# A change to a kernel

A Trainium2 kernel in Tile. Each change is traced through the code before it is run; then its result is given, and at the end why.

## The inputs

From the reference program:

~~~python
D_MODEL = 1024
BATCH = 1
SEQ = 2048
DEPTH = 1
HEAD_DIM = 64
A_Q_HEADS = 8
A_KV_HEADS = 2
A_WINDOW = 128
B_GROUPS = ((128, 1), (512, 4), (2048, 16))
B_HEADS_PER_GROUP = 8
A_WIDTH = A_Q_HEADS * HEAD_DIM
B_WIDTH = B_HEADS_PER_GROUP * HEAD_DIM
N_BRANCHES = 2
N_BUCKETS = 32
MAX_DISTANCE = 1024
REL_HEADS = A_Q_HEADS + len(B_GROUPS) * B_HEADS_PER_GROUP
PROJ_SIZES = (A_WIDTH, A_KV_HEADS * HEAD_DIM, A_KV_HEADS * HEAD_DIM,
              len(B_GROUPS) * B_WIDTH, len(B_GROUPS) * B_WIDTH, len(B_GROUPS) * B_WIDTH,
              A_WIDTH, B_WIDTH, N_BRANCHES * D_MODEL)
IN_WIDTH = sum(PROJ_SIZES)
EPS = 1e-6
NEG_INF = -1e30
kernel_name = "hybrid_gated_window_dilated_attention_block"
_drawn_inputs = setup_inputs
def setup_inputs(seed: int = 0) -> dict:
    key = jax.random.key(seed)
    ks = jax.random.split(key, 16)
    f32 = jnp.float32
    x = jax.random.normal(ks[0], (BATCH, SEQ, D_MODEL), f32)
    norm_gain = 1.0 + 0.02 * jax.random.normal(ks[1], (DEPTH, D_MODEL), f32)
    w_in = jax.random.normal(ks[2], (DEPTH, D_MODEL, IN_WIDTH), f32) * D_MODEL ** -0.5
    q_norm_a = 1.0 + 0.02 * jax.random.normal(ks[3], (DEPTH, HEAD_DIM), f32)
    k_norm_a = 1.0 + 0.02 * jax.random.normal(ks[4], (DEPTH, HEAD_DIM), f32)
    q_norm_b = 1.0 + 0.02 * jax.random.normal(ks[5], (DEPTH, HEAD_DIM), f32)
    k_norm_b = 1.0 + 0.02 * jax.random.normal(ks[6], (DEPTH, HEAD_DIM), f32)
    sink_a = 0.5 * jax.random.normal(ks[7], (DEPTH, A_Q_HEADS), f32)
    rel_bias = 0.5 * jax.random.normal(ks[8], (N_BUCKETS, REL_HEADS), f32)
    w_branch_a = jax.random.normal(ks[9], (DEPTH, A_WIDTH, D_MODEL), f32) * A_WIDTH ** -0.5
    w_branch_b = jax.random.normal(ks[10], (DEPTH, B_WIDTH, D_MODEL), f32) * B_WIDTH ** -0.5
    b_merge = 0.1 * jax.random.normal(ks[11], (DEPTH, N_BRANCHES, D_MODEL), f32)
    w_out = jax.random.normal(ks[12], (DEPTH, D_MODEL, D_MODEL), f32) * D_MODEL ** -0.5
    return {"x": x, "norm_gain": norm_gain, "w_in": w_in, "q_norm_a": q_norm_a,
            "k_norm_a": k_norm_a, "q_norm_b": q_norm_b, "k_norm_b": k_norm_b,
            "sink_a": sink_a, "rel_bias": rel_bias, "w_branch_a": w_branch_a,
            "w_branch_b": w_branch_b, "b_merge": b_merge, "w_out": w_out}
def setup_inputs(seed=0):
    import zlib
    import numpy as np
    out = dict(_drawn_inputs(seed))
    spreads = {}
    factors = {'norm_gain': 8.0,
     'q_norm_a': 8.0,
     'k_norm_a': 8.0,
     'q_norm_b': 8.0,
     'k_norm_b': 8.0,
     'sink_a': 8.0,
     'rel_bias': 3.027,
     'b_merge': 8.0}
    for name, (base, spread) in spreads.items():
        noise = np.random.default_rng([zlib.crc32(name.encode()), seed]).standard_normal(out[name].shape)
        drawn = base * np.exp(spread * noise) if base else spread * noise
        out[name] = jnp.asarray(drawn.astype(out[name].dtype))
    for name, factor in factors.items():
        out[name] = (out[name] * factor).astype(out[name].dtype)
    return out
~~~

## The kernel

This version passes the check below. Parts that the changes do not touch are left out, as marked.

~~~python
from contextlib import ExitStack
import heapq
import numpy as np
import concourse.bass as bass
import concourse.tile as tile
from concourse import mybir
from concourse.masks import make_identity
F32 = mybir.dt.float32
F16 = mybir.dt.float16
I32 = mybir.dt.int32
AF = mybir.ActivationFunctionType
OP = mybir.AluOpType
# ... lines 13 to 15 left out
S = 2048
D = 1024
NT = S // 128
NCH = D // 128
# ... lines 20 to 26 left out
SE = S + 256
NG = 12
def unit_order():
    us = [("A", 0, 0)]
    for p in range(4):
        us.append(("B", p, 1))
        if p == 0:
            us.append(("A", 1, 0))
        us.append(("B", p, 2))
        us.append(("B", p, 0))
    return us
UNITS = unit_order()
NU = len(UNITS)
NPAIR = 8 * NU
# ... lines 41 to 47 left out
B_MERGE = (-0.037, 0.133, 0.333, 0.507, 0.665, 0.991)
Y_PART = (-0.02, 0.571, 0.797, 0.981, 1.031)
GATE = (-0.062, 0.084, 0.255)
W_STEP = (0.1, 0.6, 1.9, 0.445, 4.186, 0.117, 0.301)
W_MAX = (3.542, 3.596)
# ... lines 53 to 73 stand in the diff
PT_BUFS = 4
N_BIAS_A = 384
N_BIAS_B = 256
def block_kernel(tc, x, w_units, w_gate, w_mrg, w_out, w_bra, w_brk, gain, qkg, sink, bias_a, bias_b, b_merge, out):
    nc = tc.nc
    V = nc.vector
    A = nc.scalar
    G = nc.gpsimd
    T = nc.tensor
    es = ExitStack()
    cst = es.enter_context(tc.tile_pool(name="cst", bufs=1))
    xs = ExitStack()
    xp = xs.enter_context(tc.tile_pool(name="xp", bufs=1, side="right"))
    wps = ExitStack()
    wp = wps.enter_context(tc.tile_pool(name="wp", bufs=2, side="right"))
    sm = es.enter_context(tc.tile_pool(name="sm", bufs=4))
    us = es.enter_context(tc.tile_pool(name="us", bufs=1))
    ubuf = us.tile([128, 192], F32, name="ubuf")
# ... lines 92 to 95 left out
    dr = es.enter_context(tc.tile_pool(name="dr", bufs=1, space=DRAM))
    done = set()
# ... lines 98 to 101 left out
    XH = xp.tile([128, NCH, SE], F16, name="XH")
    XL = xp.tile([128, NCH, SE], F16, name="XL")
    gp2, gi2 = [], []
# ... lines 105 to 116 left out
    wtiles = {}
# ... lines 118 to 120 left out
    def split_tiles(u):
        wfull[u] = [wp.tile([128, 3584], F16, name=f"w{k}") for k in "hl"]
        return [t[:, :3072].rearrange("p (a b) -> p a b", b=384) for t in wfull[u]]
    def w_load(u, parts=(0, 1, 2, 3)):
# ... lines 125 to 131 left out
    def norm_sum(sq, n=4):
        if held[0]:
            return None
        held[0] = held[1]
        ps = norm_bank[0]()
        T.matmul(ps[:, 0:n], lhsT=ones[:], rhs=sq, start=True, stop=True)
        return ps[:, 0:n]
# ... lines 139 to 151 left out
    def w_square(u, i):
        raw = wtiles[u][0]
        if i == 0:
            wtiles[u] += split_tiles(u) + [sm.tile([128, 4], F32, name="wsq")]
# ... lines 156 to 159 left out
        ps = norm_sum(wtiles[u][3][:])
        if ps is None:
            return False
        wtiles[u][3] = ps
    def w_pow(u):
        raw, wh, wl, ps = wtiles[u]
        s, inv = norm_pow(ps)
        wtiles[u] = [raw, s, inv, wh, wl]
    def w_hi(u, i):
# ... lines 169 to 172 left out
    def w_lo(u, i):
# ... lines 174 to 189 left out
    def rs_guess(a, n):
        y = sm.tile([128, 10], F32, name="rs_y")
        A.activation(y[:, :n], a, AF.Ln)
        A.activation(y[:, :n], y[:, :n], AF.Exp, scale=-0.5)
        return y[:, :n]
    def rs_newton(a, yv, r, n, pool):
        t = sm.tile([128, 10], F32, name="rs_t")
        tv = t[:, :n]
        if pool:
            G.tensor_tensor(tv, yv, yv, OP.mult)
            G.tensor_tensor(tv, tv, a, OP.mult)
            G.tensor_scalar(tv, tv, -0.5, 1.5, OP.mult, OP.add)
            G.tensor_tensor(r, tv, yv, OP.mult)
        else:
            V.tensor_tensor(tv, yv, yv, OP.mult)
            V.scalar_tensor_tensor(tv, tv, -0.5, a, OP.mult, OP.mult)
            V.scalar_tensor_tensor(r, tv, 1.5, yv, OP.add, OP.mult)
# ... lines 207 to 214 left out
    gp = gps.enter_context(tc.tile_pool(name="gp", bufs=1, side="right"))
# ... lines 216 to 222 left out
    def tproj(ps, wh, wl, c0, q, nch=NCH, XHt=XH, XLt=XL, ch0=0):
        for f in tproj_list(ps, wh, wl, c0, q, nch, XHt, XLt, ch0):
            f()
    def tproj_list(ps, wh, wl, c0, q, nch=NCH, XHt=XH, XLt=XL, ch0=0):
        n = 3 * nch
        ts = slice(512 * q, 512 * q + 512)
        out = []
        for ch in range(ch0, ch0 + nch):
            for w, xx in ((wh, XHt), (wh, XLt), (wl, XHt)):
                i = len(out)
                out.append(lambda w=w, xx=xx, ch=ch, i=i: T.matmul(
                    ps[:], lhsT=w[:, ch, c0:c0 + 128], rhs=xx[:, ch, ts], start=(i == 0), stop=(i == n - 1)))
        return out
    gw = {}
    def g_load(c, raw=None):
        if raw is None:
            raw = sp0.tile([128, NCH, 128], F32, name="graw", bufs=2)[:]
        nc.sync.dma_start(out=raw, in_=w_gate[c])
        gw[c] = [raw]
    def g_square(c):
        gh = sp0.tile([128, NCH, 128], F16, name="gh", bufs=2)
        gl = sp0.tile([128, NCH, 128], F16, name="gl", bufs=2)
        sq = sm.tile([128, 1], F32, name="gsq")
# ... lines 246 to 255 stand in the diff
        ih = ucol()
        V.tensor_scalar(ih[:], inv[:], 0.5 / SX, gp2[0][:], OP.mult, OP.mult)
        gw[c] = (gh, gl, ih, raw, s)
    def g_hi(c):
        gh, gl, ih, raw, s = gw[c]
        A.activation(gh[:], raw, AF.Copy, scale=s[:])
    def g_lo(c):
        gh, gl, ih, raw, s = gw[c]
# ... lines 264 to 273 stand in the diff
            th.append(gp.tile([128, 512], F32, name="yo", bufs=3))
            if m is None:
                A.activation(th[0][:], ps[:], AF.Tanh, scale=ih[:])
            else:
                i = 8 * (m % 2) + m // 2
                A.activation(th[0][:], ps[:], AF.Tanh, bias=bmh[:, i:i + 1], scale=ih[:])
        def gate():
            if m is None:
                V.scalar_tensor_tensor(th[0][:], th[0][:], 1.0, ps[:], OP.add, OP.mult)
            else:
                V.tensor_scalar(th[0][:], th[0][:], 1.0, None, OP.add)
        def store():
            d = gtd[c][:] if m is None else mgd[m % 2, m // 2]
            nc.sync.dma_start(out=d[:, 512 * q:512 * q + 512], in_=th[0][:])
            done.add(("gt", c, q))
        return tanh, gate, store
    heap, seq = [], [0]
    def at(t, f, *args):
        seq[0] += 1
        heapq.heappush(heap, (t, seq[0], f, args))
    now = [0.0]
    def until(t):
        while heap and heap[0][0] <= t:
            now[0], _, f, args = heapq.heappop(heap)
            f(*args)
    def chain(steps):
        steps = sorted(steps, key=lambda e: e[0])
        done = [0]
        def go(k):
            if done[0] < k or steps[k][1](*steps[k][2:]) is False:
                at(now[0] + .04, go, k)
            else:
                done[0] = k + 1
        for k, e in enumerate(steps):
            at(e[0], go, k)
    st = ExitStack()
    sp0 = st.enter_context(tc.tile_pool(name="sp0", bufs=1))
# ... lines 311 to 316 left out
    xts, xss, xps = {}, {}, {}
    def x_load(t):
        xts[t] = sp0.tile([128, D], F32, name="xt", bufs=XT_BUFS)
        nc.sync.dma_start(out=xts[t][:], in_=x[128 * t:128 * t + 128, :])
    def small_loads():
        nc.sync.dma_start(out=qg[:], in_=qkg.broadcast_to([128, 4, HD]))
        nc.sync.dma_start(out=snk[:], in_=sink.broadcast_to([128, 8]))
        nc.sync.dma_start(out=bmt[:], in_=b_merge)
# ... lines 325 to 331 stand in the diff
        if t == g[0]:
            xss[g] = [sm.tile([128, 4], F32, name="xss")]
        jk = sp0.tile([128, D], F16, name="jk")
        A.activation(jk[:], xts[t][:], AF.Square, accum_out=xss[g][0][:, t - g[0]:t - g[0] + 1])
# ... lines 336 to 346 stand in the diff
    gb = sp0.tile([128, D], F32, name="gb")
    def gain_load():
        nc.sync.dma_start(out=gb[:], in_=gain.broadcast_to([128, D]))
    def gain_scale():
# ... lines 351 to 357 stand in the diff
        V.tensor_scalar(gi2[0][:], s[:], 2.0 ** -14, None, OP.mult)
    def x_turn(t, h):
        xps[t, h] = ps = s_p.tile([128, 4, 128], F32, name="s")
        for c in range(4):
            cc = 4 * h + c
            T.transpose(ps[:, c, :], xts[t][:, 128 * cc:128 * cc + 128], idf[:])
    def x_hi(t, h):
        A.activation(XH[:, 4 * h:4 * h + 4, 128 * t:128 * t + 128], xps[t, h][:], AF.Copy)
    def x_lo(t, h):
        ts = slice(128 * t, 128 * t + 128)
        V.tensor_tensor(XL[:, 4 * h:4 * h + 4, ts], xps[t, h][:], XH[:, 4 * h:4 * h + 4, ts], OP.subtract)
        done.add(("x", t, h))
    def x_again(t, X):
        G.tensor_copy(X[:, :, S + 128 * t:S + 128 * t + 128], X[:, :, 128 * t:128 * t + 128])
    def head_gain(b):
        g = cst.tile([128, HD], F32, name=f"g{b}")
        V.scalar_tensor_tensor(g[:], qg[:, 2 * b, :], -(HD ** -0.5), qg[:, 2 * b + 1, :], OP.mult, OP.mult)
        m = sm.tile([128, 1], F32, name="gm")
        V.tensor_reduce(m[:], g[:], AX.X, OP.max, apply_absolute_value=True)
        s, i = pow2(m[:], f"g{b}")
        V.tensor_scalar(g[:], g[:], s[:], 2.0 ** -14, OP.mult, OP.mult)
        isig = ucol()
        nsig = ucol()
        V.tensor_scalar(isig[:], i[:], 2.0 ** -8, None, OP.mult)
        V.tensor_scalar(nsig[:], s[:], -(2.0 ** 8), None, OP.mult)
# ... lines 383 to 445 stand in the diff
    wk = main.enter_context(tc.tile_pool(name="wk", bufs=2, reuse_waits="tile"))
    bp = main.enter_context(tc.tile_pool(name="bp", bufs=1, reuse_waits="tile"))
    def xclass(X, g, r):
        return X[:].rearrange("p c (j d) -> p c d j", d=DIL[g])[:, :, r, :]
    class Unit:
        def __init__(self, u):
            self.kind, self.idx, self.g = UNITS[u]
            self.u = u
            assert ("w", u) in done
            self.wh, self.wl = wtiles[u][3:5]
            if self.kind == "A":
                self.nq, self.nk, self.nv = 4, 1, 1
                self.d, self.n = 1, NT
            else:
                self.nq, self.nk, self.nv = 2, 2, 2
                self.d = DIL[self.g]
                self.n = S // self.d // 128
            self.br = 0 if self.kind == "A" else 1
            self.shift = self.kind == "B" and self.n > 1
            self.v, self.kq, self.t, self.done = {}, {}, {}, {}
            if self.kind == "A" or self.g == 0:
                self.nm = us.tile([128, NT, self.nq], F32, name=f"nm{self.kind}", bufs=2)
# ... lines 468 to 477 left out
        def bias_load(self):
            big = self.u % 2 == 0
# ... lines 480 to 491 left out
    class Pair:
        def __init__(self, un, subsets):
            self.un, self.subsets = un, subsets
            self.nh = un.nq + un.nk
            self.ps, self.vt = {}, {}
        def matmuls(self, i):
# ... lines 498 to 500 left out
            for a, b, aligned in ((0, 128, True), (128, 384, False)) if un.shift else ((0, 384, True),):
                h, lo = subset(0, un.g, r, c, aligned), subset(1, un.g, r, c, aligned)
# ... lines 503 to 509 left out
        def plan(self, e):
# ... lines 511 to 513 left out
            steps = (self.square, self.stats, self.newton, self.scale, self.gain, self.hi, self.lo, self.swap, self.turn)
# ... lines 515 to 563 left out
        def hi(self):
            n = 2 * self.nh
            self.q = self.rw[:, :n * HD].rearrange("p (s h e) -> p s h e", s=2, e=HD)
            A.activation(self.sp[:, :, :self.nh, 0, :], self.q, AF.Copy)
        def lo(self):
            sp, nh = self.sp, self.nh
            V.tensor_tensor(sp[:, :, :nh, 1, :], self.q, sp[:, :, :nh, 0, :], OP.subtract)
# ... lines 571 to 583 left out
        def __init__(self, un, r, i, h0):
            self.un, self.r, self.i, self.h0 = un, r, i, h0
            n = un.n
            self.p0 = 0
            if un.kind == "A":
                cs = [c for c in (i - 1, i, i + 1) if 0 <= c < n]
                self.keys = [((0, c), 0, 128) for c in cs]
                self.b0 = 128 * (cs[0] - i + 1)
            elif n == 1:
                cs = [0]
                self.keys = [((r, 0), 0, 128)]
                self.b0 = 64
            else:
                cs = [i, (i + 1) % n]
                self.keys = [((r, i), 0 if i else 64, 128), ((r, (i + 1) % n), 0, 128 if i + 1 < n else 64)]
                self.b0 = self.p0 = 0 if i else 64
            self.segs = [(r, c) for c in cs]
            self.W = sum(b - a for _, a, b in self.keys)
            self.width = 128 * len(cs)
# ... lines 603 to 656 left out
        def hi(self):
            n = 2 * len(self.segs)
            self.sp = wk.tile([128, 1536], F16, name="p2", bufs=3)[:, :256 * n]
            A.activation(self.sp[:, :128 * n], self.pr, AF.Copy, scale=PSC)
        def lo(self):
            n = 2 * len(self.segs)
            V.scalar_tensor_tensor(self.sp[:, 128 * n:], self.pr, PSC, self.sp[:, :128 * n], OP.mult, OP.subtract)
# ... lines 664 to 710 left out
        def __init__(self, chunk, q, y):
            self.chunk, self.q, self.y = chunk, q, y
# ... lines 713 to 832 left out
        A.activation(v, v, AF.Square, accum_out=psq[:, 2 * k + half:2 * k + half + 1])
# ... lines 834 to 847 left out
        ps = pj_p.tile([128, 512], F32, name="pj")
# ... lines 849 to 852 left out
    for u in range(NU + 1):
        t = 8 * u
        steps = [(t + W_STEP[i], w_load, u + 1, (2 * i, 2 * i + 1)) for i in range(2)]
# ... lines 856 to 873 left out
    while t < NPAIR or heap or any(k >= t for k in fill):
        u, j = divmod(t, 8)
        steps = [(f, args) for f, *args in fill.pop(t, [])]
        if u < NU:
# ... lines 878 to 886 left out
            new = [(r, b) for r, c in subs for b in ([c - 1] if c else []) + ([c] if c == un.n - 1 else [])]
            items = [Item(un, r, b, h0) for r, b in new for h0 in ((0, 2) if un.kind == "A" else (0,))]
# ... lines 889 to 897 left out
        pos = t
        for share, f, i, args in streams:
            until(pos)
            if args is None:
                mm, after = f(i), ()
            else:
                mm, after = f(*args)
            for k, m in enumerate(mm):
                until(pos + share * k / len(mm))
                m()
            pos += share
            for k, a in enumerate(after):
                at(pos + GATE[k], a)
        until(t + .999)
        t += 1
    main.close()
    gps.close()
    PROD = (("A11", 0), ("S1", 2), ("A12", 1), ("S2", 0), ("S4", 2), ("S3", 0), ("A22", 0))
    MM, MM1 = 2.59, 1.335
    tl = ExitStack()
    ps_p = tl.enter_context(tc.tile_pool(name="fps", bufs=8, space=PSUM, reuse_waits="tile"))
    held[1] = False
    norm_bank[0] = lambda: ps_p.tile([128, 512], F32, name="fps")
    tp = tl.enter_context(tc.tile_pool(name="tp", bufs=6, reuse_waits="tile"))
# ... lines 922 to 930 stand in the diff
        return tp.tile([128, 512], F32, name="r2", bufs=3)
# ... lines 932 to 938 stand in the diff
    ysg, yig, msc, bnd, i_o = (ucol() for _ in range(5))
    def y_scale():
        m = sm.tile([128, 1], F32, name="ym")
        V.tensor_reduce(m[:], ymx[:, 8:32], AX.X, OP.max)
        V.tensor_tensor(m[:], m[:], m[:], OP.mult)
        return m
    def y_scales(ps):
        s, _ = norm_pow(ps)
# ... lines 947 to 955 left out
    def s_build(q, ch):
        a, b = slice(512 * q, 512 * q + 512), slice(1024 + 512 * q, 1536 + 512 * q)
        h11, l11, h12, l12 = XH[:, ch, a], XL[:, ch, a], XH[:, 4 + ch, a], XL[:, 4 + ch, a]
        h21, l21, h22, l22 = XH[:, ch, b], XL[:, ch, b], XH[:, 4 + ch, b], XL[:, 4 + ch, b]
        r = {}
# ... lines 961 to 983 stand in the diff
        if f[0] == "S":
            return (SH, SL)[lo][q][:, SJ[f], ch, :]
        c, t0 = ch + 4 * (f != "A11"), 512 * q + 1024 * (f == "A22")
        return X[:, c, t0:t0 + 512]
    def w_sums(b11, b12, b21, b22, like, tile):
        t = [like(tile()), b12] + [like(tile()) for _ in range(2)]
        def f1():
            V.tensor_tensor(t[0], b12, b11, OP.subtract)
        def f2():
            V.tensor_tensor(t[1], b22, b12, OP.subtract)
        def f3():
            V.tensor_tensor(t[2], t[1], b11, OP.add)
        def f4():
            V.tensor_tensor(t[3], b21, t[2], OP.subtract)
        return (b11, t[0], b21, t[2], b22, t[1], t[3]), (f1, f2, f3, f4)
    def forms(srcs, hi, lo, scale, i):
        A.activation(hi(i), srcs[i], AF.Copy, scale=scale)
    def w_ready(dc, b, n):
        u = NU + dc
        def square(i):
            raw = wtiles[u][0]
            if i == 0:
                wtiles[u].append(sm.tile([128, 4], F32, name="wsq"))
            A.activation(t2()[:].rearrange("p (c n) -> p c n", c=2), raw[:, 2 * i:2 * i + 2, :256], AF.Square,
                         accum_out=wtiles[u][1][:, i:i + 1])
        def total():
            wtiles[u].append(norm_sum(wtiles[u][1][:]))
        def power():
            raw, _, ps = wtiles[u]
            s, inv = norm_pow(ps)
            wtiles[u] = [raw, s, inv]
            wtiles[u, "im"] = im = ucol()
            V.tensor_scalar(im[:], inv[:], 0.5 / SX, gp2[0][:], OP.mult, OP.mult)
        at(b, w_load, u)
        for i in range(4):
            at(b + 6.8 + 1.3 * i, square, i)
        at(n, total)
        at(n + .6, power)
    def s_prep(dc, b):
        u = NU + dc
# ... lines 1024 to 1030 stand in the diff
                                lambda t: t[:].rearrange("p (c n) -> p c n", c=4), t4)
            wtiles[u, "forms"] = wh, wl
            r.extend((s, srcs, sums, wh, wl))
        def hi(i):
            s, srcs, _, wh, _ = r
            A.activation(wh[:, i], srcs[i], AF.Copy, scale=s[:])
        def lo(i):
            s, srcs, _, wh, wl = r
            V.scalar_tensor_tensor(wl[:, i], srcs[i], s[:], wh[:, i], OP.mult, OP.subtract)
# ... lines 1040 to 1042 left out
        for k, i in enumerate((0, 1, 2, 3, 4, 5, 6)):
            at(b + .3 + WS * k, hi, i)
            at(b + 1.1 + WS * k, lo, i)
    def std_prep(dc, b):
        u = NU + dc
        def part(i, k):
            if (u, "n") not in wtiles:
                wtiles[u, "n"] = 1
                wtiles[u] += split_tiles(u)
            (w_hi, w_lo)[k](u, i)
        for i in range(4):
            at(b + 1.2 * i, part, i, 0)
            at(b + 1.0 + 1.2 * i, part, i, 1)
# ... lines 1056 to 1061 left out
    class Std:
        def __init__(self, dc, k, q):
            self.dc, self.k, self.q, self.n, self.mm_us = dc, k, q, 1, 5.18
        def mm(self, i):
            w = wtiles[NU + self.dc]
            self.ps = bank()
            return tproj_list(self.ps, w[3], w[4], 128 * self.k, self.q)
        def after(self, i):
            t = t2()
            m_gate(t[:], self.ps[:], self.dc, self.k, std_im(self.dc), 512 * self.q, .2)
    class Seven:
        def mm(self, i):
# ... lines 1074 to 1077 left out
        def after(self, i):
# ... lines 1079 to 1096 left out
        def sum(self, j, b):
            r = self.r[j]
            self.add(r, b)
            self.out(j, r, 1.0)
        def scale(self):
            return 1.0
        def add(self, r, b):
            at(now[0] + .2, lambda: V.tensor_tensor(r[:], b[:], r[:], OP.add))
    class GateS(Seven):
        n, mm_us = 7, MM
        def __init__(self, dc, q):
            self.dc, self.q, self.b, self.r = dc, q, {}, {}
# ... lines 1109 to 1125 left out
    class SiluS(GateS):
        def __init__(self, g, q):
            super().__init__(8 + g, q)
            self.c0 = 2 + 2 * g
            self.y = {}
        def load(self, n, t0):
            self.y[n, t0] = y = t3p.tile([128, 512], F32, name="yr", bufs=4)
            nc.sync.dma_start(out=y[:], in_=ytd[self.c0 + n, :, t0:t0 + 512])
        def mm(self, i):
# ... lines 1135 to 1140 left out
        def add(self, r, b):
            at(now[0] + .2, lambda: V.scalar_tensor_tensor(r[:], b[:], self.scale(), r[:], OP.mult, OP.add))
        def silu(self, src, n, t0, d, own):
            im = wtiles[NU + self.dc, "im"]
            c, k = self.c0 + n, 4 * (self.c0 + n) + t0 // 512
            y, th = self.y[n, t0], t2()
# ... lines 1147 to 1165 left out
    pos = [0.0]
    def emit(g, i):
        until(pos[0])
        mm = g.mm(i)
        us = g.mm_us
# ... lines 1171 to 1178 left out
    def late():
        if pending:
            emit(*pending.pop(0))
    def run(g):
        emit(g, 0)
        if g.n == 1:
            late()
            return
        emit(g, 1)
        late()
        emit(g, 2)
        emit(g, 3)
        late()
        emit(g, 4)
        pending.extend(((g, 5), (g, 6)))
    def run_g(g):
        emit(g, 0)
        late()
        if g.n == 1:
            return
        for i in range(1, 6):
            emit(g, i)
        pending.append((g, 6))
    def flush():
        while pending:
            pos[0] += .3
# ... lines 1205 to 1228 stand in the diff
    at(first + GR * Y_AT + 5, lambda: y_scales(ym[1]))
    wbd = dr.tile([2, 2, 128, 7168], F16, name="wbd")
    wod = dr.tile([128, 7, 2, 4, 512], F16, name="wod")
    def piece(j, m, b):
        raw, r = [], []
        k, c = divmod(j, 2)
        sc = sb if j < 4 else so
        def tile():
            return t3p.tile([128, 256], F32, name="pc", bufs=7)
        def load():
            for h in range(2):
                for n in range(2):
                    t = tile()
                    cs = slice(512 * n + 256 * m, 512 * n + 256 * m + 256)
                    src = w_brk[k, h, c, :, cs] if j < 4 else w_out[n, :, 4 * h + j - 4, 256 * m:256 * m + 256]
                    nc.sync.dma_start(out=t[:], in_=src)
                    raw.append(t[:])
        def sums():
            r.append(w_sums(*raw, lambda t: t[:], tile))
        def place(x, i):
            return (XH, XL)[x][:, i, S:SE]
# ... lines 1250 to 1254 left out
        def hi(i):
            A.activation(place(0, i), r[0][0][i], AF.Copy, scale=sc[:])
        def lo(i):
            V.scalar_tensor_tensor(place(1, i), r[0][0][i], sc[:], place(0, i), OP.mult, OP.subtract)
# ... lines 1259 to 1262 left out
        for i in range(7):
            at(b + .9 + PS * i, hi, i)
            at(b + 1.9 + PS * i, lo, i)
        for a, e in ((0, 4), (4, 7)):
            for x in range(2):
                at(b + 1.9 + PS * (e - 1) + 1.0 + .1 * x, store, x, a, e)
    for j in range(16):
        piece(j // 2, j % 2, first + 2 * GR * P_AT[j][0] + P_AT[j][1])
    WB = [None, None]
    def wbf(k, x):
        return WB[k][x][:, :7168].rearrange("p (f c m n) -> p f c m n", f=7, c=2, m=4)
    def wb_load(k):
        if WB[k] is None:
            WB[k] = [big(x) for x in "hl"]
# ... lines 1277 to 1297 stand in the diff
    def y_build(s, k, b, b0=None):
        r = {}
        def load():
            r[0] = y = [WB[k][h][:, 7168:].bitcast(F32).rearrange("p (c t) -> p c t", c=4) for h in range(2)]
            for h in range(2):
                t0 = 128 * s + 1024 * h
                nc.sync.dma_start(out=y[h], in_=ytd[4 * k:4 * k + 4, :, t0:t0 + 128].rearrange("c p t -> p c t"))
        def sums(n):
            if n == 0:
                y = r[0]
                a11, a12, a21, a22 = y[0][:, 0:2], y[0][:, 2:4], y[1][:, 0:2], y[1][:, 2:4]
                u, v = (t2()[:].rearrange("p (s c n) -> p s c n", s=2, c=2) for _ in range(2))
                r[1] = (a11, u[:, 0], a12, u[:, 1], v[:, 1], v[:, 0], a22)
                r[2] = ((u[:, 0], a21, a22, OP.add), (u[:, 1], u[:, 0], a11, OP.subtract),
                        (v[:, 1], a12, u[:, 1], OP.subtract), (v[:, 0], a11, a21, OP.subtract))
            o, a, b, op = r[2][n]
            V.tensor_tensor(o, a, b, op)
        def hi(i):
            yf[s, k, i] = f = yp.tile([128, 2, 2, 128], F16, name=f"y{k}")
            A.activation(f[:, 0], r[1][i], AF.Copy, scale=ysg[:])
        def lo(i):
            f = yf[s, k, i]
            V.scalar_tensor_tensor(f[:, 1], r[1][i], ysg[:], f[:, 0], OP.mult, OP.subtract)
        at(b if b0 is None else b0, load)
        for n in range(4):
            at(b + Y_S + .4 * n, sums, n)
        for n, i in enumerate((0, 1, 2, 3, 4, 5, 6)):
            at(b + Y_S + .9 + .7 * n, hi, i)
            at(b + Y_S + 1.7 + .7 * n, lo, i)
    y_build(0, 0, pos[0])
    y_build(0, 1, pos[0] + 8.0, pos[0] + .01)
# ... lines 1329 to 1338 stand in the diff
    xs.close()
    rt = ExitStack()
    rp = rt.enter_context(tc.tile_pool(name="rp", bufs=1, side="right", reuse_waits="tile"))
    WO = rp.tile([128, 7, 2, 4, 512], F16, name="WO")
    def wo_load(i):
        nc.sync.dma_start(out=WO[:, i], in_=wod[:, i])
    def g_tiles(s, k):
        for h in range(2):
            for d in range(2):
                gt[s, k, h, d] = t = rp.tile([128, 4, 128], F32, name="g", bufs=16)
                t0 = 128 * s + 1024 * h
                nc.sync.dma_start(out=t[:], in_=mgd[k, 4 * d:4 * d + 4, :, t0:t0 + 128].rearrange("c p t -> p c t"))
    class Branch(Seven):
        n, mm_us = 7, MM1
        def __init__(self, s, k):
            self.s, self.k, self.b, self.r = s, k, {}, {}
# ... lines 1355 to 1382 left out
    def m_build(s, b):
# ... lines 1384 to 1393 left out
        def hi(i):
            mf[s, i] = f = rp.tile([128, 2, 4, 128], F16, name="mf", bufs=8)
            A.activation(f[:, 0], r[1][i], AF.Copy, scale=msc[:])
        def lo(i):
            f = mf[s, i]
            V.scalar_tensor_tensor(f[:, 1], r[1][i], msc[:], f[:, 0], OP.mult, OP.subtract)
# ... lines 1400 to 1405 left out
    class Out(Seven):
        n, mm_us = 7, MM
        def __init__(self, s):
            self.s, self.b, self.r, self.x = s, {}, {}, {}
        def load(self, hn):
            for h, n in hn:
                self.x[h, n] = t = rp.tile([128, 512], F32, name="xr", bufs=6)
                t0 = 128 * self.s + 1024 * h
# ... lines 1414 to 1498 left out
    w_mrg = np.stack([
        _rows(np.concatenate([w[:, 6400 + 128 * c:6528 + 128 * c], w[:, 7424 + 128 * c:7552 + 128 * c]], axis=1))
        for c in range(8)] + [_rows(w[:, 5632 + 256 * c:5888 + 256 * c]) for c in range(3)])
# ... lines 1502 to 1518 left out
    arrays, args = {}, []
# ... lines 1520 to 1528 left out
~~~

## The check

Each version is built for the chip and then run in the instruction-level simulator with its race detector on. The run must end, and the outputs must be finite and agree with the reference within bounds. A version can fail by a data race, a semaphore race, a deadlock, NaN or inf, wrong values, a read of memory that it has not written, or a refusal by the build. The simulator fills memory that was never written with NaN and refuses most reads of bytes that still belong to an earlier tile. Tile gives a tile its slot at its first write; tiles of one tag take their slots in the order in which the code first writes them, while other ready work may be reordered; a deadlock over slots is found when the kernel is built. The race detector takes semaphore waits and drains, with what follows from them, as order. Queue order serves between TensorE's matmuls and transposes, except in the row-tile case below; on another engine it does not order a compute instruction's write after an earlier compute instruction's read, whatever the distance. It also counts as data races, when nothing orders them, two engines on one PSUM bank and 32-partition quadrant, reads included; two matmuls from different row tiles of one tiling mode into one bank and quadrant; and two Pool instructions in which different Q7 cores both read or both write the same 16 partitions, the cores being counted from each operand's start partition. A wait on an engine's compute instruction covers its earlier compute instructions. Most reads of SBUF or PSUM bytes last written under another tensor's name are refused, padding included.

## Change 1, to the kernel above

~~~diff
--- before.py
+++ after.py
@@ -53,21 +53,25 @@
 G_PREP = (5.907,)
 N_PREP = (5.948, 6.756, 7.277)
 Y_MAX = (0.02, 0.445, 0.485)
-S_AT = (0.2, 44.0)
-R8, PS, Y_AT, WS, WF = {3: 4.0}, 1.2, 11.3, 2.0, .3
-P_AT = ((0, 24.0), (1, 8.0), (1, 18.0), (1, 28.0), (2, 20.0), (3, 8.0), (3, 18.0), (3, 28.0), (4, 20.0),
-        (5, 8.0), (5, 18.0), (5, 28.0), (6, 2.0), (6, 12.0), (6, 22.0), (6, 32.0))
+S_AT, S_P, S_G = (0.2, 32.0), (7.6, 9.5), 3.5
+R8, PS, Y_AT, WS, WF = {}, 1.2, 14.3, 2.0, .3
+W_AT, WB_AT, WL = {3: (.5, 20.0), 2: (35.0, 48.0)}, 16.3, 19.0
+P_AT = ((2, 20.0), (3, 4.0), (3, 13.0), (3, 22.0), (3, 31.0), (4, 20.0), (5, 4.0), (5, 13.0), (5, 22.0), (5, 31.0),
+        (6, 20.0), (7, -2.0), (7, 7.0), (7, 16.0), (7, 25.0), (7, 34.0))
 Y_S = 4.0
 M_AT = {0: (1.0, (5.0, 6.6, 8.2, 9.8, 11.4, 13.0, 14.6)), 1: (1.0, (6.5, 8.7, 10.9, 13.1, 15.3, 17.5, 19.7)),
         7: (.7, (3.5, 5.4, 7.3, 9.2, 11.1, 13.5, 26.4))}
-X_SQ = (5.098, 1.401, 9.651, 2.051)
-X_CH = (9.3, 2.65, 1.024, 0.955, 1.155, 1.305)
-X_ST = (1.3, 0.179)
-X_G = (7.5, 15.282, 45.87)
-X_GP = (2.1, 5.694, 7.094, 7.694, 8.894, 10.194)
-X_GS = 6.5
-X_W = (14.0, 38.0, 48.0, 1.1, 4.8, 5.2, 6.3, 0.6, 50.255)
-X_TH = (0.8, 2.173, 3.5)
+X_LD = ("g", 0, 1, 2, 3, "w0", 4, 5, "w1", 6, 7, 8, 9, 10, 11, 12, 13, "u")
+X_RK = (-35, 21, 20, -9)
+X_TR = 0.6
+X_NR = (-34, -92, 28)
+X_XR = (7, -126, 40, 10)
+X_GR = (29, 49)
+X_TWO = (0, 1, 2, 2)
+X_GF = (6.6, 15.2)
+X_TH = (45, 46, 85, 86, 125, 126, 165, 166)
+X_US = dict(look=0.25, land=4.3, next=1.45, late=.12, sq=1.14, st=.17, ln=.2, nw=.75, sc=1.24, tr=.8, hi=.5, lo=.62, gs=2.1, pw=1.3,
+            gh=1.06, gl=1.26, mm=.217, th=.6, gt=.63, us=.83, uh=.75, ul=.82, ag=1.0, tl=1.3)
 XT_BUFS = 14
 KQ_BUFS = 6
 VT_BUFS = 10
@@ -246,10 +250,7 @@
         A.activation(gh[:], gw[c][0], AF.Square, accum_out=sq[:])
         gw[c] += [gh, gl, sq]
     def g_sum(c):
-        ps = norm_sum(gw[c][3][:], 1)
-        if ps is None:
-            return False
-        gw[c][3] = ps
+        gw[c][3] = norm_sum(gw[c][3][:], 1)
     def g_pow(c):
         raw, gh, gl, ps = gw[c]
         s, inv = norm_pow(ps)
@@ -264,10 +265,16 @@
         V.scalar_tensor_tensor(gl[:], raw, s[:], gh[:], OP.mult, OP.subtract)
         done.add(("g", c))
     def g_step(c, q):
-        assert ("g", c) in done
         gh, gl, ih = gw[c][:3]
         ps = pj_p.tile([128, 512], F32, name="pj")
-        return tproj_list(ps, gh, gl, 0, q), gate_steps(ps, c, q, ih, None)
+        ts = slice(512 * q, 512 * q + 512)
+        out = []
+        for w, xx in ((gh, XH), (gh, XL), (gl, XH)):
+            for ch in range(NCH):
+                i = len(out)
+                out.append(lambda w=w, xx=xx, ch=ch, i=i: T.matmul(
+                    ps[:], lhsT=w[:, ch, :], rhs=xx[:, ch, ts], start=(i == 0), stop=(i == 23)))
+        return out, gate_steps(ps, c, q, ih, None)
     def gate_steps(ps, c, q, ih, m):
         th = []
         def tanh():
@@ -325,7 +332,7 @@
     def small_scales():
         V.tensor_scalar(nsnk[:], snk[:], -1.0, None, OP.mult)
         V.tensor_scalar(bmh[:], bmt[:], 0.5, None, OP.mult)
-    groups = {0: (0, 1), 1: (0, 1), 2: (2, 3), 3: (2, 3)}
+    groups = {t: tuple(i for i in range(4) if X_TWO[i] == X_TWO[t]) for t in range(4)}
     groups.update((t, tuple(range(t - t % 4, t - t % 4 + 4))) for t in range(4, NT))
     def x_square(t):
         g = groups[t]
@@ -336,11 +343,17 @@
     def x_stats(g):
         ss = xss[g][0][:, :len(g)]
         V.tensor_scalar(ss, ss, 1.0 / (D * SX * SX), EPS / (SX * SX), OP.mult, OP.add)
-        xss[g] = [ss, rs_guess(ss, len(g))]
+        xss[g] = [ss]
+    def x_guess(g):
+        if g[0] == 12:
+            A.preload_act_table_set("natural_log_exp_and_others")
+        xss[g].append(rs_guess(xss[g][0], len(g)))
     def x_newton(g):
         ss, y = xss[g]
         xss[g] = sm.tile([128, 4], F32, name="xr")
-        rs_newton(ss, y, xss[g][:, :len(g)], len(g), len(g) > 2)
+        r = xss[g][:, :len(g)]
+        rs_newton(ss, y, r, len(g), False)
+        V.tensor_scalar(r, r, gi2[0][:], None, OP.mult)
     def x_scale(t):
         i = t - groups[t][0]
         V.scalar_tensor_tensor(xts[t][:], xts[t][:], xss[groups[t]][:, i:i + 1], gb[:], OP.mult, OP.mult)
@@ -351,7 +364,6 @@
         m = sm.tile([128, 1], F32, name="gm")
         V.tensor_reduce(m[:], gb[:], AX.X, OP.max, apply_absolute_value=True)
         s, i = pow2(m[:], "x")
-        V.tensor_scalar(gb[:], gb[:], s[:], 2.0 ** -14, OP.mult, OP.mult)
         gp2.append(ucol())
         gi2.append(ucol())
         V.tensor_scalar(gp2[0][:], i[:], 2.0 ** 14, None, OP.mult)
@@ -383,63 +395,104 @@
         GT.append(g)
         ISIG.append(isig)
         NSIG.append(nsig)
-    for t in range(XT_BUFS):
-        at(.01 * t, x_load, t)
-    at(.025, gain_load)
-    at(X_GS, gain_scale)
-    at(.035, g_load, 0)
-    at(.075, g_load, 1)
-    at(2.0, small_loads)
-    def scale_time(t):
-        return X_CH[0] + X_CH[1] * t
-    def ready_time(t):
-        return scale_time(t) + sum(X_CH[2:])
+    A.preload_act_table_set("natural_log_exp_and_others")
+    class Order:
+        def __init__(self):
+            self.steps, self.end, self.free, self.on = {}, {}, {}, {}
+        def add(self, name, eng, us, deps, rank, f, *args, first=0.0):
+            assert name not in self.steps
+            self.on[name] = eng
+            self.steps[name] = (eng, us, deps, rank, f, args, first)
+        def start(self, name):
+            eng, _, deps, _, _, _, first = self.steps[name]
+            if any(d not in self.end for d in deps):
+                return None
+            late = X_TR if name[0] == "tr" and name[1] > 3 else X_US["late"]
+            return max([first, self.free.get(eng, 0.0)] + [self.end[d] + (0 if self.on.get(d) == eng else late) for d in deps])
+        def run(self):
+            while self.steps:
+                best = {}
+                for n, s in self.steps.items():
+                    t = self.start(n)
+                    if t is not None:
+                        best.setdefault(s[0], []).append((t, s[3], n))
+                eng, c = min(best.items(), key=lambda e: min(e[1])[0])
+                t0 = min(c)[0]
+                t, _, n = min((x for x in c if x[0] <= t0 + (0 if eng == "T" else X_US["look"])), key=lambda x: x[1])
+                eng, us, _, _, f, args, _ = self.steps.pop(n)
+                self.end[n] = self.free[eng] = t + us
+                at(t, f, *args)
+    od = Order()
+    us_ = X_US
+    n = 0
+    for k in X_LD:
+        for i in range(4 if k == "u" else 1):
+            f, args = {"g": (gain_load, ()), "u": (w_load, (0, (i,)))}.get(k, (x_load, (k,)))
+            if k in ("w0", "w1"):
+                f, args = g_load, (int(k[1]),)
+            at(.001 * n, f, *args)
+            od.end["ld", k, i] = us_["land"] + us_["next"] * n
+            n += 1
+            if n == 8:
+                at(.001 * n, small_loads)
+    od.add("gs", "V", us_["gs"], [("ld", "g", 0)], 0, gain_scale)
     for t in range(NT):
-        b = X_SQ[0] + X_SQ[1] * t if t < 4 else X_SQ[2] + X_SQ[3] * (t - 4)
-        at(b, x_square, t)
-        if t == groups[t][-1]:
-            at(b + X_ST[0], x_stats, groups[t])
-            at(b + X_ST[0] + X_ST[1], x_newton, groups[t])
-        b = scale_time(t)
-        at(b, x_scale, t)
+        g = groups[t]
+        if t >= XT_BUFS:
+            od.add(("ld", t, 0), "S", 3.0, [("tr", t - XT_BUFS, 1)], 0, x_load, t)
+        od.add(("sq", t), "A", us_["sq"], [("ld", t, 0)], X_RK[t // 4] + 10 * t, x_square, t)
+        if t == g[-1]:
+            od.add(("st", g), "V", us_["st"], [("sq", i) for i in g], 10 * g[0] + X_NR[0], x_stats, g)
+            od.add(("ln", g), "A", us_["ln"], [("st", g)], 10 * g[0] + X_NR[1], x_guess, g)
+            od.add(("nw", g), "V", us_["nw"], [("ln", g), "gs"], 10 * g[0] + X_NR[2], x_newton, g)
+        od.add(("sc", t), "V", us_["sc"], [("nw", g)], 10 * t + X_XR[0], x_scale, t)
         for h in range(2):
-            b = scale_time(t) + X_CH[2] + X_CH[5] * h
-            at(b, x_turn, t, h)
-            at(b + X_CH[3], x_hi, t, h)
-            at(b + X_CH[3] + X_CH[4], x_lo, t, h)
+            k = 2 * t + h
+            od.add(("tr", t, h), "T", us_["tr"] if t < 4 else .5, [("sc", t)] + ([("lo", (k - 3) // 2, (k - 3) % 2)] if k > 2 else []),
+                   10 * t + X_XR[1], x_turn, t, h)
+            od.add(("hi", t, h), "A", us_["hi"], [("tr", t, h)], 10 * t + X_XR[2], x_hi, t, h)
+            od.add(("lo", t, h), "V", us_["lo"], [("hi", t, h)], 10 * t + X_XR[3], x_lo, t, h)
         if t < 2:
             for k in range(2):
-                at(ready_time(t) + 1.0 + 1.2 * k, x_again, t, (XH, XL)[k])
-        if t + XT_BUFS < NT:
-            at(ready_time(t), x_load, t + XT_BUFS)
+                od.add(("ag", t, k), "G", us_["ag"], [("lo", t, 1)], 0, x_again, t, (XH, XL)[k])
     for c in range(2):
-        b = X_G[c]
-        chain([(b + d, f, c) for d, f in zip(X_GP[1:], (g_square, g_sum, g_pow, g_hi, g_lo))])
-    at(X_W[0], w_load, 0)
-    steps = [(X_W[2] + X_W[4], w_sum, 0), (X_W[2] + X_W[5], w_pow, 0)]
+        r = X_GR[c]
+        od.add(("gq", c), "A", us_["sq"], [("ld", f"w{c}", 0)], r, g_square, c, first=X_GF[c])
+        od.add(("gm", c), "T", .15, [("gq", c)] + ([("gp", 0)] if c else []), r, g_sum, c)
+        od.add(("gp", c), "V", us_["pw"], [("gm", c), "gs"], r, g_pow, c)
+        od.add(("gh", c), "A", us_["gh"], [("gp", c)], r, g_hi, c)
+        od.add(("gl", c), "V", us_["gl"], [("gh", c)], r + 9, g_lo, c)
+    gates = [(q, c) for q in range(4) for c in range(2)]
+    steps = {}
+    def gate_mm(i, k):
+        if k == 0:
+            steps[i] = g_step(gates[i][1], gates[i][0])
+        steps[i][0][k]()
+    def gate_after(i, k):
+        steps[i][1][k]()
+    for i, (q, c) in enumerate(gates):
+        for k in range(24):
+            deps = [("mm", i, k - 1) if k else ("mm", i - 1, 23)] if i or k else []
+            if k == 0:
+                deps += [("gh", c)] + ([("gt", i - 2)] if i > 1 else [])
+            if k < 16 and k % 4 == 0:
+                deps += [("hi" if k < 8 else "lo", t, k // 4 % 2) for t in range(4 * q, 4 * q + 4)]
+            if k == 16:
+                deps += [("gl", c)]
+            od.add(("mm", i, k), "T", us_["mm"], deps, 1000 + i, gate_mm, i, k)
+        od.add(("th", i), "A", us_["th"], [("mm", i, 23), ("ln", groups[11 if i < 2 else 15])], X_TH[i], gate_after, i, 0)
+        od.add(("gt", i), "V", us_["gt"], [("th", i)], 100 + i, gate_after, i, 1)
+        od.add(("gx", i), "S", .1, [("gt", i)], 100 + i, gate_after, i, 2)
     for i in range(4):
-        steps += [(X_W[2] + X_W[3] * i, w_square, 0, i),
-                  (X_W[2] + X_W[6] + X_W[3] * i, w_hi, 0, i), (X_W[2] + X_W[6] + X_W[7] + X_W[3] * i, w_lo, 0, i)]
-    chain(steps)
-    at(X_W[8], head_gain, 0)
-    at(X_W[8] + 1.5, head_gain, 1)
-    at(X_W[8] + 3, small_scales)
-    def stream(pos, share, mm):
-        for k, m in enumerate(mm):
-            until(pos + share * k / len(mm))
-            m()
-        return pos + share
-    pos = 0
-    for q in range(4):
-        ready = ready_time(4 * q + 3) + .1
-        pos = max(pos, ready)
-        until(pos)
-        assert all(("x", t, h) in done for t in range(4 * q, 4 * q + 4) for h in range(2))
-        for c in range(2):
-            mm, after = g_step(c, q)
-            pos = stream(pos, 5.2, mm)
-            for k, f in enumerate(after):
-                at(pos + X_TH[k], f)
+        od.add(("uq", i), "A", us_["us"], [("ld", "u", i)], 150 + i, w_square, 0, i, first=38.0)
+        od.add(("uh", i), "A", us_["uh"], ["up"], 150 + i, w_hi, 0, i)
+        od.add(("ul", i), "V", us_["ul"], [("uh", i)], 160 + i, w_lo, 0, i)
+    od.add("um", "T", .15, [("uq", i) for i in range(4)] + [("gp", 1)], 150, w_sum, 0)
+    od.add("up", "V", us_["pw"], ["um", "gs"], 150, w_pow, 0)
+    od.add("h0", "V", 1.6, [("st", groups[7])], 170, head_gain, 0, first=46.0)
+    od.add("h1", "V", 1.6, ["h0"], 170, head_gain, 1)
+    od.add("ss", "V", .2, ["h1"], 171, small_scales)
+    od.run()
     until(1e9)
     st.close()
     A.preload_act_table_set("natural_log_exp_and_others")
@@ -922,9 +975,11 @@
     sp4 = tl.enter_context(tc.tile_pool(name="sp4", bufs=2, reuse_waits="tile"))
     def big(k):
         return sp4.tile([128, 8192], F16, name=f"big{k}")
-    SH, SL = ([big(k)[:].rearrange("p (j c n) -> p j c n", j=4, c=4) for _ in range(2)] for k in "hl")
+    SH, SL = ([big(k)[:].rearrange("p (j c n) -> p j c n", j=4, c=4) for _ in range(2)][::-1] for k in "hl")
+    t4s = ExitStack()
+    t4p = t4s.enter_context(tc.tile_pool(name="t4p", bufs=3, reuse_waits="tile"))
     t3s = ExitStack()
-    t3p = t3s.enter_context(tc.tile_pool(name="t3p", bufs=7, reuse_waits="tile"))
+    t3p = t3s.enter_context(tc.tile_pool(name="t3p", bufs=8, reuse_waits="tile"))
     def t2():
         return tp.tile([128, 512], F32, name="t2")
     def r2():
@@ -932,7 +987,7 @@
     def t3():
         return t3p.tile([128, 512], F32, name="t3")
     def t4():
-        return t3p.tile([128, 512], F32, name="t4", bufs=3)
+        return t4p.tile([128, 512], F32, name="t4")
     def bank():
         return ps_p.tile([128, 512], F32, name="fps")
     (sb, ib), (so, io) = (scales[k] for k in "bo")
@@ -961,23 +1016,22 @@
         def split(j, s):
             A.activation(SH[q][:, j, ch, :], s, AF.Copy)
             V.tensor_tensor(SL[q][:, j, ch, :], s, SH[q][:, j, ch, :], OP.subtract)
-        def new(k, a, b, op):
+        def new(k, a, b, op, E=V):
             r[k] = t3()
-            V.tensor_tensor(r[k][:], a, b, op)
+            E.tensor_tensor(r[k][:], a, b, op)
         def more(k, a, op):
             V.tensor_tensor(r[k][:], r[k][:], a, op)
         def hi(j, k):
             A.activation(SH[q][:, j, ch, :], r[k][:], AF.Copy)
         def lo(j, k):
             V.tensor_tensor(SL[q][:, j, ch, :], r[k][:], SH[q][:, j, ch, :], OP.subtract)
-        return ((0, lambda: new(0, l21, l22, OP.add)), (1, lambda: new(1, h21, h22, OP.add)),
-                (2, lambda: more(1, r[0][:], OP.add)), (2.1, lambda: hi(0, 1)),
-                (3, lambda: new(5, l11, l21, OP.subtract)), (4, lambda: new(3, h11, h21, OP.subtract)),
-                (5, lambda: more(3, r[5][:], OP.add)), (5.1, lambda: hi(2, 3)), (6, lambda: lo(0, 1)),
-                (7, lambda: new(2, r[1][:], h11, OP.subtract)), (8, lambda: more(2, l11, OP.subtract)),
-                (8.1, lambda: hi(1, 2)), (9, lambda: lo(2, 3)),
-                (10, lambda: new(4, h12, r[2][:], OP.subtract)), (11, lambda: more(4, l12, OP.add)),
-                (11.1, lambda: hi(3, 4)), (12, lambda: lo(1, 2)), (13, lambda: lo(3, 4)))
+        pool = ((0, lambda: new(0, l21, l22, OP.add, G)), (1, lambda: new(1, h21, h22, OP.add, G)),
+                (2, lambda: new(5, l11, l21, OP.subtract, G)), (3, lambda: new(3, h11, h21, OP.subtract, G)))
+        rest = (lambda: more(1, r[0][:], OP.add), lambda: hi(0, 1), lambda: more(3, r[5][:], OP.add), lambda: hi(2, 3),
+                lambda: new(2, r[1][:], h11, OP.subtract), lambda: more(2, l11, OP.subtract), lambda: lo(0, 1),
+                lambda: hi(1, 2), lambda: new(4, h12, r[2][:], OP.subtract), lambda: more(4, l12, OP.add),
+                lambda: lo(2, 3), lambda: hi(3, 4), lambda: lo(1, 2), lambda: lo(3, 4))
+        return pool, rest
     SJ = {"S1": 0, "S2": 1, "S3": 2, "S4": 3}
     def xform(f, lo, ch, q):
         X = (XH, XL)[lo]
@@ -1024,7 +1078,7 @@
         r = []
         def split():
             raw, s, inv = wtiles[u]
-            wtiles[u] += split_tiles(u)
+            split_tiles(u)
             wh, wl = (w[:].rearrange("p (f c n) -> p f c n", f=7, c=4) for w in wfull[u])
             v = raw[:, :, :256]
             srcs, sums = w_sums(v[:, 0:4, 0:128], v[:, 0:4, 128:256], v[:, 4:8, 0:128], v[:, 4:8, 128:256],
@@ -1205,24 +1259,28 @@
             late()
     for q in range(2):
         for ch in range(4):
-            for d, f in s_build(q, ch):
-                at(S_AT[q] + 8.8 * ch + .62 * d, f)
-    SEQ = ((8, 0), (8, 1), (3, 0), (3, 1), (9, 0), (9, 1), (4, 0), (4, 1), (10, 0), (10, 1),
-           (5, 0), (5, 1), (6, 0), (6, 1))
+            b, e = S_AT[q] + S_P[q] * ch, S_P[q] / 14
+            pool, rest = s_build(q, ch)
+            for d, f in pool:
+                at(b - S_G + .1 * d, f)
+            for d, f in enumerate(rest):
+                at(b + e * d, f)
+    SEQ = ((3, 0), (2, 0), (3, 1), (2, 1), (8, 0), (8, 1), (4, 0), (4, 1), (9, 0), (9, 1), (5, 0), (5, 1), (10, 0), (10, 1),
+           (6, 0), (6, 1), (7, 0))
     GR = 18.13
-    first = 16 * 5.18
-    w_ready(2, .5, 21.0)
-    std_prep(2, 23.0)
-    ready = 31.0
-    for dc, free in ((8, -2.3), (3, 0), (9, 2), (4, 4), (10, 6), (5, 8), (6, 10)):
+    first = 8 * 5.18
+    for dc, (l, b) in W_AT.items():
+        w_ready(dc, l, b - 2.5)
+        s_prep(dc, b)
+        ready = b + 1.2 + 7 * WS
+    for dc, free in ((8, 3), (4, 4), (9, 6), (5, 8), (10, 10), (6, 12), (7, 14)):
         ready += R8.get(dc, 0)
-        b = max(first + GR * free + (WF if free > 0 else .3), ready + 22.0)
+        b = max(first + GR * free + (WF if free > 0 else .3), ready + WL)
         w_ready(dc, ready, b - 2.5)
         s_prep(dc, b)
         ready = b + 1.2 + 7 * WS
-    b = max(ready, first + GR * 11)
-    w_ready(7, b, b + 21)
-    std_prep(7, b + 23.0)
+    at(b + 1.3 + WS * 6, lambda: nc.sync.dma_start(out=wtiles[NU + 7][0][:, 0:4, 128:256], in_=w_mrg[7][:, 0:4, 128:256]))
+    std_prep(7, max(b + 17.5, first + GR * 16 + WF))
     ym = []
     at(first + GR * Y_AT, lambda: ym.append(y_scale()))
     at(first + GR * Y_AT + 4, lambda: ym.append(norm_sum(ym[0][:], 1)))
@@ -1277,21 +1335,21 @@
         for a, b in ((0, 4), (4, 7)):
             for x in range(2):
                 nc.sync.dma_start(out=WB[k][x][:, 1024 * a:1024 * b], in_=wbd[k, x, :, 1024 * a:1024 * b])
-    at(first + GR * 13 + 8.5, wb_load, 0)
-    for dc in (1, 2):
-        for q in range(4):
-            for k in range(2):
-                run_g(Std(dc, k, q))
+    at(first + GR * WB_AT, wb_load, 0)
+    for q in range(4):
+        for k in range(2):
+            run_g(Std(1, k, q))
+    for i, (dc, q) in enumerate(SEQ):
+        run_g(GateS(dc, q) if dc < 8 else SiluS(dc - 8, q))
+        if i == 3:
+            until(pos[0])
+            t3s.close()
+            t3s = ExitStack()
+            t3p = t3s.enter_context(tc.tile_pool(name="t3q", bufs=1, reuse_waits="tile"))
+    run_g(Std(7, 0, 1))
     until(pos[0])
     t3s.close()
-    t3s = ExitStack()
-    t3p = t3s.enter_context(tc.tile_pool(name="t3q", bufs=1, reuse_waits="tile"))
-    for dc, q in SEQ:
-        run_g(GateS(dc, q) if dc < 8 else SiluS(dc - 8, q))
-    run_g(Std(7, 0, 0))
-    run_g(Std(7, 1, 0))
-    until(pos[0])
-    t3s.close()
+    t4s.close()
     yp = tl.enter_context(tc.tile_pool(name="yp", bufs=8, reuse_waits="tile"))
     WB[1] = [big(x) for x in "hl"]
     yf, gt, mf = {}, {}, {}
@@ -1329,10 +1387,9 @@
     until(pos[0] + .02)
     wb_load(1)
     p = pos[0]
-    for q in range(1, 4):
-        for k in range(2):
-            run_g(Std(7, k, q))
-    y_build(1, 0, pos[0] + 6.0, p + 20.0)
+    for k, q in ((1, 1), (0, 3), (1, 3)):
+        run_g(Std(7, k, q))
+    y_build(1, 0, pos[0] + 6.0, p + 15.0)
     y_build(1, 1, pos[0] + 14.0, p + 20.1)
     until(pos[0])
     wps.close()
~~~

### Trace

1. The diff in order.
 - Constants: new S, W, P, Y and X tables.
 - `g_sum` loses its `None` retry; `g_step` uses an explicit 24-matmul list on tag `pj`.
 - `groups` becomes (0,), (1,), (2,3), then fours. `x_guess` is split off, `gb` is no longer scaled, and `gi2` goes into `xr`.
 - A host-side `Order` schedules the x, gate and unit-0 work (tags `xt`, `s`, `pj`, `yo`, `xss`, `xr`).
 - `SH`/`SL` are reversed; `t4` gets pool `t4p`; `t3p` has 8 slots.
 - `s_build` moves four ops to Pool.
 - `s_prep` drops `wtiles[u] +=`.
 - The tail is reordered: dc 2 and half of dc 7 become seven-product groups, with a reload of `raw`.
 - `wb_load`, the pool closes and the last Std list move.

2. Scaling. Before, `gb` carried s·2^-14. Now `x_newton` multiplies `r` by `gi2[0]`, which `gain_scale` sets to s·2^-14. `nw` names `gs` as a dependency, so the column is written before the read. The product r·gain·x has the same factor.

3. Loads. `X_LD` holds tiles 0..13, exactly `XT_BUFS` = 14. Tiles 14 and 15 load after `("tr", 0, 1)` and `("tr", 1, 1)`, the last readers of the oldest `xt` tiles. `small_loads` comes at n = 8, long before `head_gain` at 46.

4. Gate matmuls. Are operands traced before their reads? k = 0 waits on `hi` h = 0 of four tiles and k = 4 on h = 1. k = 8 and 12 wait on `lo` h = 0 and 1, and k = 16 on `gl`. ch 0..3 belongs to h = 0, so k = 0..3 is covered; k = 8..15 reads XL likewise. `start` is at i = 0 and `stop` at 23. Gate i waits for `gt` i-2, and interleaved norm matmuls take a tile from `norm_bank`, as the retained helper does. The serial `mm` dependencies keep the group in order.

5. Norm hold. `norm_sum` returns `None` while held. `gm` 1 waits on `gp` 0 and `um` waits on `gp` 1, so each sum follows the previous `norm_pow`. Where the hold is released is left out; this ordering is what the release needs.

6. `s` tiles: `tr` k depends on `lo` k-3. `hi` on ScalarE and `lo` on VectorE read one bank, and `lo` also reads what `hi` wrote, so the pair is ordered. The Trainium skill makes concurrent reads of one bank and quadrant a collision; here the data dependency separates them.

7. `Order` compares (t, rank, name). Could a string meet a tuple at equal t and rank, which raises in Python? "up" has rank 150 and `("lo", 11, h)` 150; "h0" has 170 and `("lo", 13, h)` 170. A tie needs both bound by the same `free`. Near the end, three transposes cycle in .6+.5+.12+.5+.12+.62 = 2.46, or .82 per `lo`, of which the `lo` itself takes .62 on V. If that leaves V gaps, a late `lo` may start after `free`. This is not settled by hand; it stays a small risk of a build error.

8. `s_build`. Pool gets SBUF operands only, fp16 in and fp32 out, all at partition 0. Tags per ch: r0, r1, r5, r3, r2, r4 = 6 of 8 slots. The next ch's Pool ops come at b+4.1 for q = 0, after rest step 7 (.543 each). By then r0, r1 and r5 are finished, so tiles 8 and 9 reuse r0 and r5. q = 1 finishes at 32+28.5+8.8 = 69.3, and (3,1) starts near 75. Order holds.

9. Timeline. first = 41.44, GR = 18.13. `run_g` leaves product 6 pending, so item i starts at first+GR·i-2.59 and the previous product 6 runs over the 2.59 after GR·i.
 - dc 3 is formed 20..35, read at 41.
 - dc 2 is formed 48..63, read at 57. Form 0 is ready by 49.1; form 6, at 61.1, precedes product 1 at 62.
 - dc 8: 96..111, read at 111.4.
 - dc 4 at 130.3, 9 at 164.5, 5 at 198.7, 10 at 232.9, 6 at 267.1, 7 at 301.3. Each plus 15.2 precedes its item (dc 7: 316.5 against 329).

10. `wh`/`wl`, two slots: dc 1, 3, then 2 (dc 1 ended at 41.44), 8 (3 ends by item 3), 4 (2 ends by 4), 9, 5, 10, 6, 7, then Std 7 at 16·GR. Each takes the slot of the older ended weight. A first write may be traced about 2 before the last matmul reader; that reader needs neither the new tile nor anything traced behind that write on ScalarE, so no cycle forms.

11. dc 7 reload. `w_sums` overwrites `b12` = `v[:, 0:4, 128:256]` with b22-b12. The last `hi`/`lo` of it are at b+10.3 and b+11.1; the reload comes at b+13.3 into exactly that block. `std_prep` follows at about 331.8. Because `s_prep` no longer appends, `wtiles` is [raw, s, inv, wh, wl] and `w[3]`, `w[4]` are the Std halves. (7,0) uses `"forms"`.

12. Coverage. `GateS(7, 0)` gives token quarters 0 and 2 for both k. Std covers (0,1), (1,1), (0,3), (1,3). dc 2 gets (2,0) and (2,1). Nothing is missing.

13. `SH` reversal. `WB[0]` is loaded at 16.3·GR, +5.4 after GR·16. (6,1), the last reader of q = 1, has its product 6 in by +2.6. q = 0 is still read by (7,0), so `WB[0]` takes the q = 1 slot, whose last reader ends first. `WB[1]` comes after (7,0).

14. Y scale. `ymx[:, 8:32]` is read at 14.3·GR. (10,1) is item 13 and its product 6 ends at 14·GR+2.59, leaving 2.85 for the last silu. The silu's own times are left out; a late column would be read unwritten. The margin looks sufficient.

15. Pieces. Spacing falls to 9. Stores of forms 0..3 are at b+6.5, the next `hi(0)` at b+9.9. Stores of 4..6 are at b+10.1, the next `hi(4)` at b+14.7. Piece 0 starts at 4·GR+20, after `t3q` opens. The last ends near 339, before `wo_load`.

16. Pools and space. `t3s` opens above `t4s` and closes first, both times. Early bytes: 8·2048+3·2048 = 22 KiB against 20 KiB; the old later phase was 8+7+6 = 21 KiB. The total cannot be formed.

17. Forecast. The riskiest access is the reused `raw` of dc 7, closed by the reload into the exact block `w_sums` overwrites. Left open are the host sort tie, 1 KiB of space and the silu margin. A pass is the most likely result.

Verdict before the run: it passes the check (chance of passing: 77 in 100).

### Result

The version read memory that it had not written, or went out of bounds.

~~~text
RuntimeError: Attempt to read data for sbuf tensor wsq_24803 (id: 2605) accessed memory that's potentially conflicting with
  - wsq_21085 (line 159, 
~~~

## Trying a fix

The message, cut after "(line 159,", says that a read of `wsq_24803` meets bytes of `wsq_21085`, an older tile of that tag; line 159, left out, is likely the accumulator of `w_square`. In the tail `w_ready` puts the four squares at b + 6.8 + 1.3·i and `total` at n. The change's `W_AT` gives dc 2 the pair (35.0, 48.0): squares at 41.8, 43.1, 44.4 and 45.7, but `total` at 48 - 2.5 = 45.5. The norm matmul thus reads column 3 before its square is traced. A repair must put the fourth square before 45.5. The load has room: dc 3's last `lo` is at 20 + 1.1 + 12 = 33.1. Moving `b` instead would shift the forms. Dc 3 (11.2 against 17.5) and the loop (ready + 10.7 against at least ready + 16.5) are sound.

~~~diff
--- before.py
+++ after.py
@@ -56,5 +56,5 @@
 S_AT, S_P, S_G = (0.2, 32.0), (7.6, 9.5), 3.5
 R8, PS, Y_AT, WS, WF = {}, 1.2, 14.3, 2.0, .3
-W_AT, WB_AT, WL = {3: (.5, 20.0), 2: (35.0, 48.0)}, 16.3, 19.0
+W_AT, WB_AT, WL = {3: (.5, 20.0), 2: (34.0, 48.0)}, 16.3, 19.0
 P_AT = ((2, 20.0), (3, 4.0), (3, 13.0), (3, 22.0), (3, 31.0), (4, 20.0), (5, 4.0), (5, 13.0), (5, 22.0), (5, 31.0),
         (6, 20.0), (7, -2.0), (7, 7.0), (7, 16.0), (7, 25.0), (7, 34.0))
~~~

With the load at 34.0 the squares fall at 40.8, 42.1, 43.4 and 44.7, so all four columns are written before `total` at 45.5. The load still follows dc 3's last `lo` at 33.1, and the forms stay at 48. No tile or byte is added; only `t2` tiles interleave differently. What the stop may have hidden lies later: the 2.85 left for the last silu before `y_scale`, and dc 7's reload. Both look sound, so a pass is likely. Chance of passing: 77 in 100.

The patched version passed the check.

The run confirms that the earlier load cures the fault: the sum is now traced after all four squares and so waits for them. The patched version was not run on a chip. It gives up one unit of the load's delay.

"line 159, left out" is false: the first hunk adds four lines, so it is printed line 155, where `w_square` makes its `wsq`. "must" is too strong: a later sum would serve. "only `t2` tiles" omits the load and squares, which move too. The judgement that the load has room rests on `w_load`, whose lines are left out.

## Why change 1 failed

Tile orders accesses as they are traced, and the heap traces by time, so a read placed before a write does not wait for it. Before the change, `w_ready(2, .5, 21.0)` left 9.8 between last square and sum.

A chip would really read stale bytes in column 3. Whether the outputs suffer depends on `norm_pow`, left out: `s` and `inv` come from one sum, so an error may cancel.

The trace in hindsight. Step 9 missed the fault, though its times are right. It says "dc 3 is formed 20..35" and "dc 2 is formed 48..63", timing only `s_prep` against the products, and took for granted that each `w_ready` had finished. The offsets printed in `w_ready` would have settled it.

Step 5 checked the order of norm sums only for the first phase and their hold, never the writers of their operand.

Step 17 named the reused `raw` of dc 7 as the riskiest access; the read that failed was of dc 2's `wsq`, which its list of open points does not contain.

Step 7 also misread a rank: `lo` takes `10 * t + X_XR[3]` with `X_XR[3]` = 10, so `("lo", 11, h)` has rank 120 and `("lo", 13, h)` has 140. The 40 is `X_XR[2]`, which belongs to `hi`. The `lo` that shares rank 150 with "up" is `("lo", 14, h)`, and none reaches the 170 of "h0".

The open points of step 7 and step 16, the sort tie and the space, did not stop the build: the message comes from a read in the simulator. The silu margin of step 14 is the same in the patched version, which passed, so it was enough.

To carry over. When a change retimes steps that a heap traces by time, compare the trace time of each read that moves, or whose writer moves, with that of the last write it needs, partial writes included, because Tile follows the traced order.
